# A change to a kernel

A Trainium2 kernel in raw Bass. Each change is traced through the code before it is run; then its result is given, and at the end why.

## The inputs

From the reference program:

~~~python
D_MODEL = 1024
BATCH = 1
SEQ = 256
DEPTH = 4
N_MIXERS = 3
N_FOX_LAYERS = (DEPTH + 2) // 3
N_HGRN_LAYERS = (DEPTH + 1) // 3
N_CONV_LAYERS = DEPTH // 3
FOX_HEADS = 16
FOX_HEAD_DIM = D_MODEL // FOX_HEADS
FOX_BLOCK = 128
FOX_IN_WIDTH = 3 * D_MODEL + FOX_HEADS
FORGET_BIAS_INIT = 1.0
HGRN_EXPAND = 128
HGRN_HEADS = D_MODEL // HGRN_EXPAND
HGRN_KEY_DIM = HGRN_EXPAND
HGRN_VAL_DIM = D_MODEL // HGRN_HEADS
HGRN_KEY_WIDTH = HGRN_HEADS * HGRN_KEY_DIM
HGRN_VAL_WIDTH = HGRN_HEADS * HGRN_VAL_DIM
HGRN_IN_WIDTH = 2 * HGRN_KEY_WIDTH + 2 * HGRN_VAL_WIDTH
HGRN_CHUNK = 64
CONV_WIDTH = 3
N_GROUPS = 4
EXPERTS_PER_GROUP = 8
N_EXPERTS = N_GROUPS * EXPERTS_PER_GROUP
TOP_K = 2
EXPERT_DIM = 256
DEEPNORM_ALPHA = (2 * DEPTH) ** 0.25
DEEPNORM_BETA = (8 * DEPTH) ** -0.25
LN_EPS = 1e-5
RMS_EPS = 1e-6
kernel_name = 'hybrid_fox_hgrn2_shortconv_hmoe_deepnorm'
_drawn_inputs = setup_inputs
def setup_inputs(seed: int = 0) -> dict:
    key = jax.random.key(seed)
    ks = jax.random.split(key, 22)
    d = D_MODEL
    return {
        'x': _normal(ks[0], (BATCH, SEQ, d), 1.0),
        'ln_mix_g': 1.0 + _normal(ks[1], (DEPTH, d), 0.02),
        'ln_mix_b': _normal(ks[2], (DEPTH, d), 0.02),
        'ln_ffn_g': 1.0 + _normal(ks[3], (DEPTH, d), 0.02),
        'ln_ffn_b': _normal(ks[4], (DEPTH, d), 0.02),
        'fox_w_in': _normal(ks[5], (N_FOX_LAYERS, d, FOX_IN_WIDTH), d ** -0.5),
        'fox_b_f': FORGET_BIAS_INIT + _normal(ks[6], (N_FOX_LAYERS, FOX_HEADS), 0.1),
        'fox_w_out': _normal(ks[7], (N_FOX_LAYERS, d, d), d ** -0.5 * DEEPNORM_BETA),
        'hgrn_w_in': _normal(ks[8], (N_HGRN_LAYERS, d, HGRN_IN_WIDTH), d ** -0.5),
        'hgrn_lb_logits': _normal(ks[9], (DEPTH, HGRN_KEY_WIDTH), 0.1),
        'hgrn_norm_g': 1.0 + _normal(ks[10], (N_HGRN_LAYERS, HGRN_VAL_DIM), 0.02),
        'hgrn_w_out': _normal(ks[11], (N_HGRN_LAYERS, HGRN_VAL_WIDTH, d), HGRN_VAL_WIDTH ** -0.5 * DEEPNORM_BETA),
        'conv_w_in': _normal(ks[12], (N_CONV_LAYERS, d, 3 * d), d ** -0.5),
        'conv_w': _normal(ks[13], (N_CONV_LAYERS, CONV_WIDTH, d), CONV_WIDTH ** -0.5),
        'conv_w_out': _normal(ks[14], (N_CONV_LAYERS, d, d), d ** -0.5 * DEEPNORM_BETA),
        'moe_w_group': _normal(ks[15], (DEPTH, d, N_GROUPS), d ** -0.5),
        'moe_b_group': _normal(ks[16], (DEPTH, N_GROUPS), 0.01),
        'moe_w_expert': _normal(ks[17], (DEPTH, d, N_EXPERTS), d ** -0.5),
        'moe_b_expert': _normal(ks[18], (DEPTH, N_EXPERTS), 0.01),
        'moe_w_gate': _normal(ks[19], (DEPTH, N_EXPERTS, d, EXPERT_DIM), d ** -0.5),
        'moe_w_up': _normal(ks[20], (DEPTH, N_EXPERTS, d, EXPERT_DIM), d ** -0.5),
        'moe_w_down': _normal(ks[21], (DEPTH, N_EXPERTS, EXPERT_DIM, d), EXPERT_DIM ** -0.5 * DEEPNORM_BETA),
    }
def setup_inputs(seed=0):
    import zlib
    import numpy as np
    out = dict(_drawn_inputs(seed))
    spreads = {}
    factors = {'fox_b_f': 3.877,
     'hgrn_lb_logits': 6.402,
     'hgrn_norm_g': 7.12,
     'moe_b_group': 8.0,
     'moe_b_expert': 8.0}
    for name, (base, spread) in spreads.items():
        noise = np.random.default_rng([zlib.crc32(name.encode()), seed]).standard_normal(out[name].shape)
        drawn = base * np.exp(spread * noise) if base else spread * noise
        out[name] = __import__('jax').numpy.asarray(drawn.astype(out[name].dtype))
    for name, factor in factors.items():
        out[name] = (out[name] * factor).astype(out[name].dtype)
    return out
~~~

## The kernel

This version passes the check below. Parts that the changes do not touch are left out, as marked.

~~~python
import math
from contextlib import ExitStack
import numpy as np
import concourse.bass as bass
from concourse import mybir
F32 = mybir.dt.float32
I32 = mybir.dt.int32
ACT = mybir.ActivationFunctionType
ALU = mybir.AluOpType
AX = mybir.AxisListType.X
P = 128
D = 1024
KD = D // P
T = 256
TC = T // P
DEPTH = 4
HEADS, HD = 16, 64
HH, HK = 8, 128
CW = 3
NG, EG = 4, 8
NE = NG * EG
ED = 256
FC = ED // P
HB = 512
NH = D // HB
# ... lines 26 to 28 left out
QE = 4
W = P // QE
NQ = NE // QE
NW = T // W
GU = 4
# ... lines 34 to 40 stand in the diff
MORE = (NW - 1) * NQ
FREE = 1
KINDS = [layer % 3 for layer in range(DEPTH)]
IN_UNITS = {0: 6, 1: 8, 2: 6}
WEIGHTS_FIRST = {0: range(4), 1: (2, 3), 2: range(6)}
HGRN_ORDER = [2, 3, 0, 1, 4, 5, 6, 7]
MIX_UNITS = {k: n + NH for k, n in IN_UNITS.items()}
MIX_AT = [sum(MIX_UNITS[KINDS[i]] + NQ * QU for i in range(l)) for l in range(DEPTH)]
MOE_AT = [MIX_AT[l] + MIX_UNITS[KINDS[l]] for l in range(DEPTH)]
PACKED = MOE_AT[-1] + NQ * QU
# ... lines 51 to 65 stand in the diff
    return at, nth
SLOT_OF, NTH = slot_plan()
LEVELS = [64, 32, 16, 8, 4, 2, 1]
NL = len(LEVELS) + 1
DIRECT = 3
NM = NL - DIRECT
def constants():
    i, j = np.arange(P)[:, None], np.arange(P)[None, :]
    parts = {
        "tri": i <= j, "ones": np.ones((P, P)), "strict": i < j,
        "alpha": np.eye(P) * ALPHA,
        "causal": np.concatenate([(j > i) * BIG, np.zeros((P, P)), (j > i) * BIG], 1),
        "iota": np.broadcast_to(np.arange(W) + 1, (P, W)),
        "eps": np.full((P, 1), LN_EPS),
        "rev": np.broadcast_to(EG - np.arange(EG), (P, EG)),
    }
    spans, masks = [], []
    for m in LEVELS:
        block_i, block_j = i // (2 * m), j // (2 * m)
        mid = block_j * 2 * m + m
        later = (j >= mid) & (i >= mid) & (i <= j)
# ... lines 87 to 103 stand in the diff
        self.of = {"A": 0, "V": 0}
        self.user, self.before = {}, {}
    def add(self, key, bank, drainer):
        self.no[key] = len(self.no) + 1
# ... lines 108 to 110 left out
        self.before[key] = self.user.get(bank)
        self.user[bank] = key
    def mark(self, name, banks):
        self.before[name] = [self.user[b] for b in banks if b in self.user]
# ... lines 115 to 188 left out
def build(nc, a, out):
    with ExitStack() as ctx:
        def sb(name, shape, dt=F32):
            return ctx.enter_context(nc.sbuf_tensor(name, shape, dt))
        def sem(name):
            return ctx.enter_context(nc.semaphore(name))
# ... lines 195 to 198 left out
        const = sb("const", [P, CONST.shape[1]])
        work = sb("work", [P, EARLY_AT + EARLY * UNIT])
        extra = work[:, O_AT + TC * D:]
        small = sb("small", [P, 512])
        w_router = sb("w_router", [P, KD, NG + NE])
        b_router = sb("b_router", [P, DEPTH, NG + NE])
        taps = sb("taps", [P, CW, KD])
        most = sb("most", [P, DEPTH], I32)
        psum = ctx.enter_context(nc.psum_tensor("psum", [P, 8, HB], F32))
        def table(name):
            return const[:, CONST_AT[name][0]:CONST_AT[name][1]]
# ... lines 210 to 217 stand in the diff
            if len(shape) == 1:
                return v
            names = "abcd"[:len(shape)]
            spec = f"p ({' '.join(names)}) -> p {' '.join(names)}"
            return v.rearrange(spec, **{k: s for k, s in zip(names[:-1], shape[:-1])})
        qa = region(work, 0, [HEADS, T])
        ka = region(work, 4096, [HEADS, T])
        v_sb = region(work, 8192, [TC, D])
        o_sb = region(work, O_AT, [TC, D])
        cum = region(work, O_AT, [2, T])
# ... lines 228 to 235 stand in the diff
        nmax = region(extra, 1952, [3, TC])
        rsum = region(extra, 1958, [2, TC])
        oT = region(work, 0, [KD, T])
        affine = region(work, EARLY_AT, [2, D])
        qT = region(work, 0, [HH, T])
        kT = region(work, 2048, [HH, T])
        fg = region(work, 4096, [TC, D])
        i_sb = region(work, 6144, [TC, D])
# ... lines 244 to 249 stand in the diff
        square = region(extra, 5888, [TC, P])
        norm_g = region(small, 384, [HK])
        ssq = region(small, 336, [TC, HH])
        ssq_t = region(small, 352, [TC, HH])
        rms = region(small, 368, [TC, HH])
        bT = region(work, 0, [KD, T])
# ... lines 256 to 268 stand in the diff
        lnv = region(small, 30, [TC])
        rstd = region(small, 32, [TC])
        nt = region(small, 34, [TC])
        nmr = region(small, 36, [TC])
        lg = region(small, 40, [TC, NG + NE])
# ... lines 274 to 285 left out
        w2 = region(small, 234, [TC])
        cmax = region(small, 236, [1])
        lb_in_sb = region(small, 240, [DEPTH, KD])
        lb_e = region(small, 272, [DEPTH, KD])
# ... lines 290 to 306 stand in the diff
        bank_filled = sem("bank_filled")
        drained_by = {"A": sem("drained_act"), "V": sem("drained_dve")}
        x_ready, z_ready = [sem(f"x_ready{c}") for c in range(TC)], sem("z_ready")
        nmr_ready, last_ready = sem("nmr_ready"), sem("last_ready")
        var_ready, seed_ready = sem("var_ready"), sem("seed_ready")
        ones_set = sem("ones_set")
        dve_step, act_step = sem("dve_step"), sem("act_step")
        lfz_ready, lfe_ready, lf_ready = sem("lfz_ready"), sem("lfe_ready"), sem("lf_ready")
        nmax_ready, p_ready = sem("nmax_ready"), sem("p_ready")
        fg_ready, log_ready = sem("fg_ready"), sem("log_ready")
        lbx_ready, lbe_ready, diag_ready = sem("lbx_ready"), sem("lbe_ready"), sem("diag_ready")
        sg_ready, qd_ready, kd_ready, sc_ready, ssq_ready, on_ready = (
            sem(n) for n in ("sg_ready", "qd_ready", "kd_ready", "sc_ready", "ssq_ready", "on_ready"))
        ssqe_ready, rms_seed = sem("ssqe_ready"), sem("rms_seed")
        pad_set, y_conv = sem("pad_set"), sem("y_conv")
        dge_ready, ege_ready, picked_ready, most_ready = (sem(n) for n in ("dge_ready", "ege_ready", "picked_ready", "most_ready"))
        cmax_ready = sem("cmax_ready")
        MOE = ("sel_ready", "gathered", "xw_ready", "silu_ready", "h_ready", "hT_filled", "hT_ready",
               "y0_ready", "y1_ready", "sel_made")
        first = {n: sem(f"{n}_1") for n in MOE}
        more = {n: sem(f"{n}_n") for n in MOE + ("combined", "shifted")}
        first["unit_used"], more["unit_used"] = unit_used, sem("unit_used_n")
        more_in = [sem(f"more_in{s}") for s in range(RING)]
        out_written = sem("out_written")
        def spare(sems):
            return FREE if sems is more else 0
        def filled(key):
            return bank_filled, FILLS.no[key]
        def drained(key):
# ... lines 336 to 343 left out
        def moe_used(l, v):
            return unit_used, NQ * QU * l + v + 1
# ... lines 346 to 361 left out
        def _(sp):
            def load(at, *unit):
                if unit == ("mix", 0, 0):
                    for s in range(PARTS):
                        cols = slice(s * UNIT // PARTS, (s + 1) * UNIT // PARTS)
                        sp.dma_start(slot(*unit)[:, cols], a["units"][at][:, cols]).then_inc(
                            part_in[s - 1] if s else unit_in[SLOT_OF[unit]], 16)
                elif unit[0] == "moe" and unit[2] == NQ * QU - 1:
                    for j in range(FC):
                        cols = slice(j * UNIT // FC, (j + 1) * UNIT // FC)
                        sp.dma_start(slot(*unit)[:, cols], a["units"][at][:, cols]).then_inc(
                            half_in if j else unit_in[SLOT_OF[unit]], 16)
                else:
                    sp.dma_start(slot(*unit), a["units"][at]).then_inc(unit_in[SLOT_OF[unit]], 16)
            def mixer(l):
                for m in range(MIX_UNITS[KINDS[l]]):
                    if m >= RING:
                        sp.wait_ge(*mix_used(l, m - RING))
                    elif l:
# ... lines 381 to 394 stand in the diff
                for v in range(NQ * QU):
                    if v < SLOTS:
                        slot_freed(l, v)
                    else:
                        sp.wait_ge(*moe_used(l, v - SLOTS))
                    load(MOE_AT[l] + v, "moe", l, v)
            def load_quad(l, q, u, to, into):
                sp.dma_start(to, a["units"][bass.ds(q * QU + (MOE_AT[l] + u), 1)].rearrange("n p c -> p (n c)")).then_inc(into, 16)
            def experts_more(l, runs):
                sp.wait_ge(unit_used, NQ * QU * (l + 1))
                with sp.Fori(0, NW - 1) as w:
                    with sp.Fori(0, NQ) as q:
# ... lines 407 to 414 stand in the diff
            for l in range(DEPTH):
                mixer(l)
                experts(l)
                runs = more_path(sp, l, runs, experts_more)
                sp.wait_ge(more["unit_used"], runs * (MORE * QU) + FREE)
            for c in range(TC):
                sp.wait_ge(last_ready, 2 * (c + 1))
                sp.dma_start(out[0, c * P:(c + 1) * P, :], x[:, c, :]).then_inc(out_written, 16)
            sp.wait_ge(out_written, 16 * TC)
        @block.gpsimd
        def _(pool):
# ... lines 426 to 433 left out
            def load_last_affine():
                l = DEPTH - 1
                pool.wait_ge(*moe_used(l, [v for v in range(NQ * QU) if SLOT_OF["moe", l, v] == RING][-1]))
                for g, name in enumerate(("ln_ffn_g", "ln_ffn_b")):
                    pool.dma_start(affine[:, g, :], a[name][l].partition_broadcast(P)).then_inc(last_in, 16)
            pool.dma_start(affine_t[:].rearrange("p j g k -> p (j g k)"), a["affine"]).then_inc(affine_in, 16)
            for l in range(DEPTH):
                kind, j = KINDS[l], KINDS[:l].count(KINDS[l])
                if kind == 0:
                    if l:
                        pool.wait_ge(x_ready[1], 4 * l - 2)
                    pool.dma_start(wf, a["fox_w_f"][j].rearrange("(k p) c -> p k c", p=P)).then_inc(wf_in, 16)
                    pool.dma_start(bf, a["fox_b_f"][j].partition_broadcast(P)).then_inc(wf_in, 16)
# ... lines 447 to 449 left out
                if l:
                    pool.wait_ge(*filled(("logits", l - 1)))
# ... lines 452 to 455 left out
                if kind == 0:
                    nc.gpsimd.memset(qa[64:66, :, :], 1.0).then_inc(ones_set, 1)
                    pool.wait_ge(*drained(("f", l)))
                    nc.gpsimd.memset(ka[64:66, :, :], 1.0).then_inc(ones_set, 1)
                    pool.wait_ge(ones_set, 2 * (j + 1))
                    pool.wait_ge(*drained(("cum", l)))
                    pool.dma_start(qa[65:66, :, :], cum[0:HEADS, 0:1, :]).then_inc(cum_in, 16)
                    pool.dma_start(ka[64:65, :, :], cum[0:HEADS, 1:2, :]).then_inc(cum_in, 16)
                elif kind == 1:
                    for h in range(HH):
                        pool.wait_ge(*drained(("E", l, h, TC - 1, 1)))
# ... lines 467 to 476 left out
        def _(pe):
            for s in (first["hT_filled"], more["hT_filled"], more["unit_used"], more["combined"]):
                pe.sem_inc(s, FREE)
            pe.wait_ge(const_in, 16)
            def free(key):
                before = FILLS.before[key]
                for b in before if isinstance(before, list) else [before] if before else []:
                    pe.wait_ge(*drained(b))
# ... lines 485 to 556 left out
            def attention(l, j):
# ... lines 558 to 572 left out
                pe.wait_ge(tables_in, 16)
# ... lines 574 to 579 left out
                pe.wait_ge(*drained(("q", l, 3)))
                pe.wait_ge(*drained(("k", l, 3)))
                pe.wait_ge(*drained(("v", l, 1, 1)))
                pe.wait_ge(cum_in, 32 * (j + 1))
                for h in range(HEADS + 3):
# ... lines 585 to 590 left out
                    if 2 <= h < HEADS + 2:
# ... lines 592 to 594 left out
                        pe.wait_ge(p_ready, j * HEADS + g + 1)
# ... lines 596 to 598 left out
                    if h >= 3:
# ... lines 600 to 602 left out
                        pe.wait_ge(*drained(("PT", l, g)))
# ... lines 604 to 608 left out
                o_transposes(l, lambda c: drained(("O", l, HEADS - 1)))
                free(("z banks", l))
                residual()
                pe.wait_ge(*drained(("oT", l, 1, 0)))
                pe.wait_ge(*drained(("oT", l, 1, 1)))
                output_projection(l, oT)
            def hgrn(l):
# ... lines 616 to 624 left out
                for c in range(TC):
                    for half in range(2):
                        pe.wait_ge(fg_ready, TC * half + c + 1)
                        transposes(("kT", l, c, half),
                                   [fg[:, c, (4 * half + i) * P:(4 * half + i + 1) * P] for i in range(4)])
                for m in range(2):
                    tokens_unit(l, 4 + m, "i", m)
                for m in range(2):
# ... lines 633 to 638 stand in the diff
                        for c in range(TC):
                            for b in range(2):
                                key = ("E", l, h, c, b)
                                free(key)
                                lfh = fg[:, c, h * P:(h + 1) * P]
                                if b == 0 or c == 0:
                                    last = nc.tensor.matmul(bank(key), lfh, spans[:, b * HB:(b + 1) * HB], start=True, stop=True)
                                else:
                                    nc.tensor.matmul(bank(key, 3 * P), lfh, spans[:, HB:HB + 3 * P], start=True, stop=True)
                                    last = nc.tensor.matmul(bank(key, P, 3 * P), lfh, tri, start=True, stop=True)
                                last.then_inc(bank_filled, 1)
                    if 1 <= h <= HH:
# ... lines 651 to 657 left out
                        for c in range(TC):
                            key = ("sc", l, g, c)
                            free(key)
                            for i in range(DIRECT, NL - 1):
                                kk = qk[:, g % 2, c, i, :]
                                nc.tensor.matmul(bank(key, P, (i - DIRECT) * P), kk, kk, start=True, stop=True)
                            for i, m in enumerate(LEVELS[:DIRECT]):
                                for b in range(P // (2 * m)):
                                    at = 2 * m * b
# ... lines 667 to 677 left out
                    if h >= 2:
# ... lines 679 to 681 left out
                        pe.wait_ge(*drained(("X", l, g)))
# ... lines 683 to 691 left out
                pe.wait_ge(*drained(("oT", l, 1, 0)))
                pe.wait_ge(*drained(("oT", l, 1, 1)))
# ... lines 694 to 702 left out
            def gather(sems, n, par, half, to=1):
                pe.wait_ge(sems["sel_made"], n + 1)
                if to == 1:
                    pe.wait_ge(sems["xw_ready"], n * 2 + (half + FREE))
# ... lines 707 to 712 left out
            def quad(sems, n, par, slots, ahead, last_quad):
                pe.wait_ge(sems["h_ready"], n + FREE)
                for u in range(GU):
# ... lines 716 to 720 left out
                    pe.wait_ge(*slots[u][1])
                    w = slots[u][0].rearrange("p (t e k f) -> p e k t f", t=2, e=QE, f=ED)
                    for kk in range(KD // GU):
                        k = u * (KD // GU) + kk
# ... lines 725 to 731 stand in the diff
                    gather(sems, n + 1, 1 - par, 0)
                pe.wait_ge(sems["h_ready"], n + (1 + FREE))
                pe.wait_ge(sems["y1_ready"], n + FREE)
                for i in range(FC):
                    nc.tensor.transpose(psum[:, 3, i * P:(i + 1) * P], h_sb[:, i * P:(i + 1) * P], ident)
                pe.wait_ge(sems["sel_ready"], n + 1)
                for c in range(TC):
                    last = nc.tensor.transpose(psum[:, 3, (FC + c) * P:(FC + c + 1) * P], selg[:, par, c, :], ident)
                last.then_inc(sems["hT_filled"], 1)
                if ahead:
                    gather(sems, n + 1, 1 - par, 1)
                pe.wait_ge(sems["hT_ready"], n + 1)
                pe.wait_ge(sems["y0_ready"], n + FREE)
                def down(h):
                    pe.wait_ge(*slots[GU + h][1])
                    w = slots[GU + h][0].rearrange("p (j e c) -> p e j c", e=QE, j=FC)
                    for j in range(FC):
                        if j and h == NH - 1 and last_quad and sems is first:
                            pe.wait_ge(half_in, 16 * (n // NQ + 1))
                        for e in range(QE):
                            rows = slice(W * e, W * (e + 1))
# ... lines 753 to 755 left out
                def combine(h):
                    pe.wait_ge(sems[("y0_ready", "y1_ready")[h]], n + (1 + FREE))
                    for c in range(TC):
                        last = nc.tensor.matmul(psum[:, 4 + NH * c + h, :], hT[:, FC + c, :], y_sb[:, h * HB:(h + 1) * HB],
                                                start=False, stop=last_quad, skip_group_check=True)
                        if last_quad and sems is first and h == NH - 1:
                            last.then_inc(z_ready, 1)
# ... lines 763 to 828 left out
        def _(act):
# ... lines 830 to 837 left out
            def scaled(j, k, dst, src):
                return nc.scalar.activation(dst, src, ACT.Identity, scale=affine_t[:, j, 0, k:k + 1], bias=affine_t[:, j, 1, k:k + 1])
            def x_drains(j):
                for half in range(2):
# ... lines 842 to 846 left out
                    for i in range(4):
                        ins = scaled(j, 4 * half + i, xT[:, 4 * half + i, 0:P], bank(key, P, i * P))
# ... lines 849 to 869 left out
            def attention(l, j):
# ... lines 871 to 876 left out
                for m in range(4):
                    key = ("q", l, m)
                    act.wait_ge(*filled(key))
                    for s in range(2):
                        ins = nc.scalar.activation(qa[0:HD, 4 * m + s:4 * m + s + 3:2, :],
                                                   psum[HD * s:HD * (s + 1), FILLS.bank[key], :].rearrange("p (m t) -> p m t", m=2),
                                                   ACT.Copy, scale=HD ** -0.5)
                    ins.then_inc(drained_by["A"], 1)
# ... lines 885 to 890 left out
                for h in range(HEADS + 2):
                    if h >= 2:
                        drain(("PT", l, h - 2), pT[:, h % 2, :], bank(("PT", l, h - 2), 3 * P))
                    if h < HEADS:
                        act.wait_ge(nmax_ready, j * HEADS + h + 1)
                        for c in range(TC):
                            cols = slice(0, P) if c == 0 else slice(P, 3 * P)
                            e = sm[:, h % 3, cols]
                            ins = nc.scalar.activation(e, e, ACT.Exp, scale=-1.0,
                                                       bias=nmax[:, h % 3, c:c + 1], accum_out=psums[:, h, c:c + 1])
                        ins.then_inc(p_ready, 1)
                o_drains(l)
            def hgrn(l):
# ... lines 904 to 907 left out
                for h in range(NH):
                    key, cols = ("lb", l, h), slice(h * HB, (h + 1) * HB)
                    act.wait_ge(*filled(key))
# ... lines 911 to 914 left out
                for c in range(TC):
                    for half in range(2):
                        key = ("kT", l, c, half)
                        drain(key, kT[:, 4 * half:4 * half + 4, c * P:(c + 1) * P],
# ... lines 919 to 926 left out
                for h in range(HH + 2):
# ... lines 928 to 935 left out
                    if h >= 2:
                        g = h - 2
                        act.wait_ge(*filled(("pv", l, g)))
                        act.wait_ge(ssq_ready, g)
                        for c in range(TC):
                            ins = nc.scalar.activation(square[:, c, :], bank(("pv", l, g), P, c * P), ACT.Square,
                                                       accum_out=ssq[:, c, g:g + 1])
                        ins.then_inc(ssq_ready, 1)
# ... lines 944 to 947 left out
                for name, to in (("b", bT), ("c", zT[:, :, CW - 1:PADT])):
                    for m in range(4):
                        drain((name, l, m), to[:, 2 * m:2 * m + 2, :], bank((name, l, m)).rearrange("p (m t) -> p m t", m=2))
# ... lines 951 to 957 stand in the diff
                nc.scalar.activation(silu_g, psum[:, 0, 0:ED], ACT.Silu).then_inc(sems["silu_ready"], 1)
                if ahead:
                    tokens(l, sems, n + 1, 1 - par, 0)
                    tokens(l, sems, n + 1, 1 - par, 1)
                act.wait_ge(sems["unit_used"], n * QU + (QU + spare(sems)))
                nc.scalar.activation(y_sb[:, HB:D], psum[:, 3, :], ACT.Copy).then_inc(sems["y1_ready"], 1)
            def experts(l):
                tokens(l, first, l * NQ, 0, 0)
                tokens(l, first, l * NQ, 0, 1, 2)
# ... lines 967 to 971 left out
            def experts_more(l, runs):
                with act.Fori(0, NW - 1) as w:
                    with act.Fori(0, NQ) as q:
                        n = runs * MORE + w * NQ + q
# ... lines 976 to 978 left out
            act.wait_ge(affine_in, 16)
            for sems in (first, more):
                act.sem_inc(sems["xw_ready"], FREE)
                act.sem_inc(sems["y1_ready"], FREE)
# ... lines 983 to 990 stand in the diff
                    attention(l, KINDS[:l].count(0))
                elif KINDS[l] == 1:
                    hgrn(l)
# ... lines 994 to 1006 left out
        def _(dve):
            v = nc.vector
            steps = [0]
            def step(ins):
                steps[0] += 1
                ins.then_inc(dve_step, 1)
# ... lines 1013 to 1015 left out
            def x_drains(j):
                for half in range(2):
                    key = ("xT", j, 1, half)
                    dve.wait_ge(*filled(key))
# ... lines 1020 to 1023 left out
                    for i in range(4):
                        k = 4 * half + i
                        ins = v.tensor_scalar(xT[:, k, P:T], bank(key, P, i * P), affine_t[:, j, 0, k:k + 1],
                                              affine_t[:, j, 1, k:k + 1], ALU.mult, ALU.add)
                    ins.then_inc(drained_by["V"], 1)
            def o_drains(l):
                for c in range(TC):
                    key = ("oT", l, c, 1)
                    dve.wait_ge(*filled(key))
# ... lines 1033 to 1039 left out
            def norm(j):
                z = [[psum[:, 4 + NH * c + h, :] for h in range(NH)] for c in range(TC)]
                def statistics(c):
                    dve.wait_ge(z_ready, TC * j + c + 1)
# ... lines 1044 to 1062 left out
                if j == 2 * DEPTH - 1:
                    dve.wait_ge(last_in, 32)
                    for c in range(TC):
                        statistics(c)
                        for h in range(NH):
                            ins = v.scalar_tensor_tensor(out=x[:, c, h * HB:(h + 1) * HB], in0=z[c][h], scalar=mv[:, c, 0:1],
# ... lines 1069 to 1089 left out
            def attention(l, j):
                key = ("f", l)
                dve.wait_ge(wf_in, 32 * (j + 1))
                dve.wait_ge(*filled(key))
                v.tensor_tensor(lf_z, bank(key, TC * HEADS).rearrange("p (c h) -> p c h", c=TC),
                                bf.unsqueeze(1).to_broadcast([P, TC, HEADS]), ALU.add).then_inc(drained_by["V"], 1)
                dve.wait_ge(*drained(key))
# ... lines 1097 to 1100 left out
                for m in range(4):
                    key = ("k", l, m)
                    dve.wait_ge(*filled(key))
                    for s in range(2):
                        ins = v.tensor_copy(ka[0:HD, 4 * m + s:4 * m + s + 3:2, :],
                                            psum[HD * s:HD * (s + 1), FILLS.bank[key], :].rearrange("p (m t) -> p m t", m=2))
                    ins.then_inc(drained_by["V"], 1)
                key = ("cum", l)
                dve.wait_ge(*filled(key))
                c16 = psum[0:HEADS, FILLS.bank[key], 0:T]
                v.tensor_copy(cum[0:HEADS, 0, :], c16)
                v.tensor_scalar(cum[0:HEADS, 1, :], c16, -1.0, None, ALU.mult).then_inc(drained_by["V"], 1)
                if l == 0:
                    lower_bounds()
                for h in range(HEADS + 3):
                    if h < HEADS:
                        key = ("S", l, h)
                        dve.wait_ge(*filled(key))
                        if h >= 3:
                            dve.wait_ge(*filled(("PT", l, h - 3)))
                        s = sm[:, h % 3, :]
                        v.tensor_tensor(s, causal, bank(key, 3 * P), ALU.subtract).then_inc(drained_by["V"], 1)
                        dve.wait_ge(*drained(key))
                        v.tensor_reduce(nmax[:, h % 3, 0:1], s[:, 0:P], AX, ALU.min)
                        v.tensor_reduce(nmax[:, h % 3, 1:2], s[:, P:3 * P], AX, ALU.min).then_inc(nmax_ready, 1)
                    if h >= 3:
                        g = h - 3
                        key = ("O", l, g)
                        dve.wait_ge(p_ready, j * HEADS + g + 1)
                        step(v.reciprocal(rsum[:, g % 2, :], psums[:, g, :]))
                        dve.wait_ge(*filled(key))
                        for c in range(TC):
                            ins = v.tensor_scalar(o_sb[:, c, g * HD:(g + 1) * HD], bank(key, HD, c * P + (g % 2) * HD),
                                                  rsum[:, g % 2, c:c + 1], None, ALU.mult)
                        ins.then_inc(drained_by["V"], 1)
# ... lines 1136 to 1147 left out
            def hgrn(l):
# ... lines 1149 to 1151 left out
                for h in range(NH):
                    for c in range(TC):
                        f, cols = fg[:, c, h * HB:(h + 1) * HB], slice(h * HB, (h + 1) * HB)
                        dve.wait_ge(*drained(("fg", l, h, c)))
                        dve.wait_ge(*drained(("lb", l, h)))
                        step(v.tensor_tensor(f, f, lbs[:, 1, cols], ALU.mult))
                        v.tensor_tensor(f, f, lbs[:, 0, cols], ALU.add).then_inc(fg_ready, 1)
                dve.wait_ge(norm_in, 16)
                for h in range(NH):
                    for c in range(TC):
                        g = sg_sb[:, c, h * HB:(h + 1) * HB].rearrange("p (h v) -> p h v", v=HK)
# ... lines 1163 to 1168 stand in the diff
                        for i, m in enumerate(LEVELS):
                            e = qk[:, h % 2, :, i, :].rearrange("p c (b s m) -> p c b s m", s=2, m=m)[:, :, :, 1, :]
                            q = qT[:, h, :].rearrange("p (c b s m) -> p c b s m", c=TC, s=2, m=m)[:, :, :, 1, :]
                            v.tensor_tensor(e, e, q, ALU.mult)
                        e = qk[:, h % 2, 1, NL - 1, :]
                        v.tensor_tensor(e, e, qT[:, h, P:T], ALU.mult).then_inc(qd_ready, 1)
                    if 1 <= h <= HH:
                        g = h - 1
                        for c in range(TC):
                            dve.wait_ge(sc_ready, TC * g + c)
                            key = ("sc", l, g, c)
                            dve.wait_ge(*filled(key))
# ... lines 1181 to 1183 left out
                            dve.wait_ge(*filled(("dg", l, g)))
                            ins = v.tensor_tensor(masked[:, NM - 1, :], bank(("dg", l, g), P, c * P), ident, ALU.mult)
                            if c == TC - 1:
                                ins.then_inc(drained_by["V"], 1)
                                dve.wait_ge(*drained(("dg", l, g)))
                            else:
                                step(ins)
                                dve.wait_ge(*drained(key))
                            v.tensor_reduce(scT[:, g % 2, c, :], masked.rearrange("p i t -> p t i"), AX,
                                            ALU.add).then_inc(sc_ready, 1)
                    if h >= 2:
                        g = h - 2
                        key = ("pv", l, g)
                        dve.wait_ge(*filled(key))
# ... lines 1198 to 1201 left out
                dve.wait_ge(*drained(key))
# ... lines 1203 to 1210 left out
            def convolution(l):
                dve.wait_ge(taps_in, 16 * CW)
                dve.wait_ge(pad_set, 1)
                for m in range(4):
                    key = ("h", l, m)
                    two = slice(2 * m, 2 * m + 2)
                    dve.wait_ge(*drained(("c", l, m)))
                    dve.wait_ge(*filled(key))
# ... lines 1219 to 1221 left out
                    dve.wait_ge(*drained(key))
                    for w in range(CW):
                        for k in (2 * m, 2 * m + 1):
                            z, tap = zT[:, k, w:w + T], taps[:, w, k:k + 1]
                            if w == 0:
                                ins = v.tensor_scalar(yT[:, k, :], z, tap, None, ALU.mult)
                            else:
                                ins = v.scalar_tensor_tensor(out=yT[:, k, :], in0=z, scalar=tap, in1=yT[:, k, :],
# ... lines 1230 to 1232 left out
            def first_best(*searches):
                for part in range(5):
                    for of, n, largest, at, ranks, onehot in searches:
                        if part == 0:
                            ins = v.tensor_reduce(largest, of, AX, ALU.max)
                        elif part == 1:
                            ins = v.tensor_tensor(ranks, of, over(largest, n), ALU.is_equal)
                        elif part == 2:
                            back = rev[:, 0:n].unsqueeze(1).unsqueeze(1).to_broadcast([P, TC, of.shape[2], n])
                            ins = v.tensor_tensor(ranks, ranks, back, ALU.mult)
                        elif part == 3:
                            ins = v.tensor_reduce(at, ranks, AX, ALU.max)
                        else:
                            ins = v.tensor_tensor(onehot, ranks, over(at, n), ALU.is_equal)
# ... lines 1247 to 1298 left out
            def quad(sems, n, ahead):
# ... lines 1300 to 1306 left out
                v.tensor_copy(y_sb[:, 0:HB], psum[:, 2, :]).then_inc(sems["y0_ready"], 1)
# ... lines 1308 to 1317 left out
            def experts_more(l, runs):
                dve.wait_ge(z_ready, TC * (2 * l + 2))
                with dve.Fori(0, NW - 1) as w:
                    v.tensor_scalar(rank, rank, float(-W), None, ALU.add).then_inc(more["shifted"], 1)
# ... lines 1322 to 1331 left out
            dve.wait_ge(affine_in, 16)
# ... lines 1333 to 1351 left out
def packed(inputs):
# ... lines 1353 to 1355 left out
    for l in range(DEPTH):
# ... lines 1357 to 1367 left out
        both = moe[:, :GU].reshape(NQ, GU, P, 2, QE, KD // GU, ED)
        for t, name in enumerate(("moe_w_gate", "moe_w_up")):
            both[:, :, :, t] = inputs[name][l].reshape(NQ, QE, GU, KD // GU, P, ED).transpose(0, 2, 4, 1, 3, 5)
        moe[:, :GU] = both.reshape(NQ, GU, P, UNIT)
        moe[:, GU:] = inputs["moe_w_down"][l].reshape(NQ, QE, FC, P, NH, HB).transpose(0, 4, 3, 2, 1, 5).reshape(NQ, NH, P, UNIT)
    return units
def packed_affine(inputs):
    rows = [[inputs[f"ln_{sub}_{name}"][l] for name in "gb"] for l in range(DEPTH) for sub in ("mix", "ffn")]
    return np.ascontiguousarray(np.asarray(rows, np.float32).reshape(2 * DEPTH, 2, KD, P).transpose(3, 0, 1, 2).reshape(P, -1))
# ... lines 1377 to 1385 stand in the diff
    aps = {n: nc.dram_tensor(f"in_{n}", v.shape, mybir.dt.from_np(v.dtype), kind="ExternalInput").ap() for n, v in arrays.items()}
    out = nc.dram_tensor("out", (1, T, D), F32, kind="ExternalOutput").ap()
    build(nc, aps, out)
    r = run_bass_kernel_spmd(nc, [{f"in_{n}": v for n, v in arrays.items()}], core_ids=[0])
    return r.results[0]["out"]
~~~

## The check

Each version is built for the chip and then run in the instruction-level simulator with its race detector on. The run must end, and the outputs must be finite and agree with the reference within bounds. A version can fail by a data race, a semaphore race, a deadlock, NaN or inf, wrong values, a read of memory that it has not written, or a refusal by the build. The simulator fills memory that was never written with NaN and refuses most reads of bytes that still belong to an earlier tile.

## Change 1, to the kernel above

~~~diff
--- before.py
+++ after.py
@@ -34,7 +34,7 @@
 QU = GU + FC
 UNIT = 4096
 RING = 6
-EARLY = 3
+EARLY = 5
 SLOTS = RING + EARLY
 PARTS = 4
 WINDOW_LIMIT = W
@@ -51,15 +51,17 @@
 def slot_plan():
     at, nth, held = {}, {}, [0] * SLOTS
     order = list(range(RING))
-    early = list(range(RING, SLOTS))
+    e0, e1, e2, e3, e4 = range(RING, SLOTS)
     def put(unit, slot):
         held[slot] += 1
         at[unit], nth[unit] = slot, held[slot]
     for l in range(DEPTH):
         for m in range(MIX_UNITS[KINDS[l]]):
             put(("mix", l, m), order[m % RING])
-        r = {0: [2, 3, 4, 5, "e", 0, 1], 1: [4, 5, 0, 1, "e", 2, 3], 2: ["e", 2, 3, 4, 5, 0, 1]}[KINDS[l]]
-        cycle = [s for k in r for s in ((early[-1:] + early[:-1] if KINDS[l] == 0 else early) if k == "e" else [order[k]])]
+        r = [order[k] for k in range(RING)]
+        cycle = {0: r[2:] + [e3, e4, e0, e2, e1] + r[:2],
+                 1: r[4:] + r[:2] + [e0, e1, e2, e3, e4] + r[2:4],
+                 2: [e1, e2, e3, e4] + r[2:] + [r[0], e0, r[1]]}[KINDS[l]]
         for v in range(NQ * QU):
             put(("moe", l, v), cycle[v % SLOTS])
         order = [s for s in (cycle * 2)[NQ * QU % SLOTS:][:SLOTS] if s < RING]
@@ -87,17 +89,17 @@
         earlier = (j < mid) & (i > j) & (i < mid)
         spans.append(later | earlier)
         masks.append((block_i == block_j) & (i < mid) & (j >= mid))
-    parts["spans"] = np.concatenate(spans + [i > j], 1)
-    parts["masks"] = np.concatenate([sum(masks[:DIRECT + 1])] + masks[DIRECT + 1:], 1)
     parts["ident"] = np.eye(P)
     at, n = {}, 0
     for name, a in parts.items():
         at[name] = (n, n + a.shape[1])
         n += a.shape[1]
-    return np.concatenate([np.asarray(a, np.float32) for a in parts.values()], 1), at
-CONST, CONST_AT = constants()
-EARLY_AT = 6160
-O_AT = EARLY_AT + UNIT
+    tables = np.concatenate(spans + [i > j] + [sum(masks[:DIRECT + 1])] + masks[DIRECT + 1:], 1).astype(np.float32)
+    return np.concatenate([np.asarray(a, np.float32) for a in parts.values()], 1), at, tables
+CONST, CONST_AT, TABLES = constants()
+EARLY_AT = 4688
+O_AT = 10240
+TABLES_AT = EARLY_AT + (EARLY - 1) * UNIT
 class Fills:
     def __init__(self):
         self.no, self.bank, self.drainer, self.count = {}, {}, {}, {}
@@ -210,8 +212,6 @@
         ident, ones, tri, strict = (table(n) for n in ("ident", "ones", "tri", "strict"))
         ln_eps = table("eps")
         alpha_i, causal, iota, rev = (table(n) for n in ("alpha", "causal", "iota", "rev"))
-        spans = table("spans")
-        masks = const[:, CONST_AT["masks"][0]:CONST_AT["ident"][1]]
         def region(t, at, shape):
             n = int(np.prod(shape))
             v = t[:, at:at + n]
@@ -228,8 +228,8 @@
         lf = region(work, O_AT + 512, [TC, HEADS])
         lf_t = region(work, O_AT + 544, [TC, HEADS])
         lf_z = region(work, O_AT + 576, [TC, HEADS])
-        wf = region(work, 5568, [KD, HEADS])
-        bf = region(work, 5696, [HEADS])
+        wf = region(work, 4544, [KD, HEADS])
+        bf = region(work, 4672, [HEADS])
         sm = region(extra, 0, [3, 384])
         pT = region(extra, 1152, [2, 384])
         psums = region(extra, 1920, [HEADS, TC])
@@ -244,6 +244,8 @@
         sg_sb = region(work, 8192, [TC, D])
         lbs = region(work, O_AT, [2, D])
         lb_diag = region(work, 6144, [KD, P])
+        tables = region(work, TABLES_AT, [TABLES.shape[1]])
+        spans, masks = tables[:, 0:NL * P], tables[:, NL * P:]
         qk = region(extra, 0, [2, TC, NL, P])
         masked = region(extra, 4096, [NM, P])
         scT = region(extra, 5120, [2, 3, P])
@@ -256,13 +258,13 @@
         PADT = T + CW - 1
         zT = region(work, 2048, [KD, PADT])
         yT = region(work, 2048 + KD * PADT, [KD, T])
-        xw = region(work, 0, [2, KD, P])
-        sel = region(work, 2048, [2, TC, P])
-        selg = region(work, 2560, [2, TC, P])
-        silu_g = region(work, 3072, [ED])
-        h_sb = region(work, 3328, [ED])
-        hT = region(work, 3584, [FC + TC, P])
-        y_sb = region(work, 4096, [D])
+        xw = region(work, 0, [KD, P])
+        sel = region(work, 1024, [2, TC, P])
+        selg = region(work, 1536, [2, TC, P])
+        silu_g = region(work, 2048, [ED])
+        h_sb = region(work, 2304, [ED])
+        hT = region(work, 2560, [FC + TC, P])
+        y_sb = region(work, 3072, [D])
         stats = region(small, 0, [TC, 2, 6])
         mv = region(small, 24, [TC, 2])
         ve = region(small, 28, [TC])
@@ -290,17 +292,17 @@
         lb_m = region(small, 304, [KD])
         lb_s = region(small, 312, [KD])
         lb_v = region(small, 320, [KD])
-        picked = region(work, 5120, [TC, NE])
-        gates = region(work, 5184, [TC, NE])
-        rank = region(work, 5248, [TC, NE])
-        a1 = region(work, 5312, [TC, NE])
-        a2 = region(work, 5376, [TC, NE])
-        le = region(work, 5440, [TC, NE])
-        ranks = region(work, 5504, [TC, NE])
+        picked = region(work, 4096, [TC, NE])
+        gates = region(work, 4160, [TC, NE])
+        rank = region(work, 4224, [TC, NE])
+        a1 = region(work, 4288, [TC, NE])
+        a2 = region(work, 4352, [TC, NE])
+        le = region(work, 4416, [TC, NE])
+        ranks = region(work, 4480, [TC, NE])
         const_in, b_in, w_r_in, wf_in, taps_in, lb_in, cum_in, norm_in = (
             sem(n) for n in ("const_in", "b_in", "w_r_in", "wf_in", "taps_in", "lb_in", "cum_in", "norm_in"))
         x_in = [sem(f"x_in{c}") for c in range(TC)]
-        affine_in, last_in, tables_in = sem("affine_in"), sem("last_in"), sem("tables_in")
+        affine_in, last_in, tables_in, spans_in = (sem(n) for n in ("affine_in", "last_in", "tables_in", "spans_in"))
         unit_in = [sem(f"unit_in{s}") for s in range(SLOTS)]
         part_in, half_in = [sem(f"part_in{s}") for s in range(1, PARTS)], sem("half_in")
         unit_used, half_ready = sem("unit_used"), sem("half_ready")
@@ -381,14 +383,19 @@
                         before = [v for v in range(NQ * QU) if SLOT_OF["moe", l - 1, v] == SLOT_OF["mix", l, m]][-1]
                         sp.wait_ge(*moe_used(l - 1, before))
                     load(MIX_AT[l] + m, "mix", l, m)
+                    if KINDS[l] == 1 and m == RING - 1:
+                        sp.wait_ge(*moe_used(l - 1, NQ * QU - 1))
+                        sp.dma_start(tables, a["tables"]).then_inc(spans_in, 16)
             def slot_freed(l, v):
                 s = SLOT_OF["moe", l, v]
                 if s < RING:
                     sp.wait_ge(*mix_used(l, [m for m in range(MIX_UNITS[KINDS[l]]) if SLOT_OF["mix", l, m] == s][-1]))
-                elif KINDS[l] == 1:
+                elif KINDS[l] == 1 or (KINDS[l] == 0 and s == RING + 1):
                     sp.wait_ge(*filled(("oT", l, TC - 1, 1)))
-                elif KINDS[l] == 0 and s < SLOTS - 1:
-                    sp.wait_ge(*filled(("O", l, HEADS - 1) if s == RING else ("oT", l, TC - 1, 1)))
+                elif KINDS[l] == 0 and s in (RING, RING + 2):
+                    sp.wait_ge(*filled(("O", l, HEADS - 1)))
+                elif KINDS[l] == 2 and s == RING:
+                    sp.wait_ge(z_ready, TC * (2 * l + 1))
                 elif l:
                     sp.wait_ge(*moe_used(l - 1, NQ * QU - 1))
             def experts(l):
@@ -407,8 +414,8 @@
                         sp.wait_ge(more["unit_used"], runs * (MORE * QU) + w * (NQ * QU) + q * QU + FREE)
                         for u in range(QU):
                             load_quad(l, q, u, ring[:, u, :], more_in[u])
-            tables = CONST_AT["ident"][0]
-            sp.dma_start(const[:, tables:], a["const"][:, tables:]).then_inc(const_in, 16)
+            first_const = CONST_AT["ident"][0]
+            sp.dma_start(const[:, first_const:], a["const"][:, first_const:]).then_inc(const_in, 16)
             for c in range(TC):
                 sp.dma_start(x[:, c, :], a["x"][0, c * P:(c + 1) * P, :]).then_inc(x_in[c], 16)
             runs = 0
@@ -633,6 +640,7 @@
                     tokens_unit(l, 6 + m, "g", m)
                 pe.wait_ge(*drained(("q", l, 3)))
                 pe.wait_ge(log_ready, 4)
+                pe.wait_ge(spans_in, 16)
                 pe.wait_ge(*drained(("i", l, 1, 1)))
                 for h in range(HH + 2):
                     if h < HH:
@@ -725,7 +733,7 @@
                         for e in range(QE):
                             rows = slice(W * e, W * (e + 1))
                             last = nc.tensor.matmul(psum[rows, 0, :].rearrange("p (t f) -> p t f", t=2),
-                                                    xw[:, par, k, rows], w[:, e, kk],
+                                                    xw[:, k, rows], w[:, e, kk],
                                                     start=(k == 0), stop=(k == KD - 1))
                     last.then_inc(sems["unit_used"], 1)
                 if ahead:
@@ -951,7 +959,7 @@
             def tokens(l, sems, n, par, half, at=1):
                 act.wait_ge(sems["gathered"], n * 2 + half + 1)
                 for i in range(4):
-                    ins = scaled(2 * l, 4 * half + i, xw[:, par, 4 * half + i, :], psum[:, at, i * P:(i + 1) * P])
+                    ins = scaled(2 * l, 4 * half + i, xw[:, 4 * half + i, :], psum[:, at, i * P:(i + 1) * P])
                 ins.then_inc(sems["xw_ready"], 1)
             def quad(l, sems, n, par, ahead):
                 act.wait_ge(sems["unit_used"], n * QU + (GU + spare(sems)))
@@ -983,8 +991,8 @@
             nc.scalar.preload_act_table_set("natural_log_exp_and_others")
             x_drains(-1)
             act.wait_ge(part_in[-1], 16)
-            tables = CONST_AT["ident"][0]
-            act.dma_start(const[:, 0:tables], a["const"][:, 0:tables]).then_inc(tables_in, 16)
+            first_const = CONST_AT["ident"][0]
+            act.dma_start(const[:, 0:first_const], a["const"][:, 0:first_const]).then_inc(tables_in, 16)
             runs = 0
             for l in range(DEPTH):
                 if KINDS[l] == 0:
@@ -1163,6 +1171,7 @@
                         dve.wait_ge(*drained(("g", l, h, c)))
                         v.tensor_tensor(g, g, norm_g.unsqueeze(1).to_broadcast([P, 4, HK]), ALU.mult).then_inc(sg_ready, 1)
                 dve.wait_ge(sg_ready, 4)
+                dve.wait_ge(spans_in, 16)
                 for h in range(HH + 2):
                     if h < HH:
                         dve.wait_ge(*drained(("E", l, h, TC - 1, 1)))
@@ -1377,9 +1386,10 @@
 def kernel(**inputs):
     import concourse.bacc as bacc
     from concourse.bass_utils import run_bass_kernel_spmd
-    nc = bacc.Bacc("TRN2", target_bir_lowering=False, num_devices=1)
+    nc = bacc.Bacc("TRN2", target_bir_lowering=False, num_devices=1, dynamic_dma_scratch_size=4096)
     arrays = {n: np.ascontiguousarray(inputs[n]) for n in INS}
     arrays["const"] = CONST
+    arrays["tables"] = TABLES
     arrays["affine"] = packed_affine(inputs)
     arrays["units"] = packed({n: np.asarray(v) for n, v in inputs.items()})
     arrays["fox_w_f"] = np.ascontiguousarray(np.asarray(inputs["fox_w_in"])[:, :, 3 * D:])
~~~

### Trace

1. Hunks in order.
- `EARLY` goes 3→5, so `SLOTS` is 11 and `work` is resized.
- `slot_plan`: new cycles with e0..e4 (slots 6..10).
- `constants`: spans and masks leave `const` for `TABLES`. `EARLY_AT` 4688, `O_AT` 10240, `TABLES_AT` 21072.
- Old `spans`/`masks` views removed; `wf` moves to 4544 and `bf` to 4672.
- New `tables`, `spans`, `masks` views in `work`.
- MoE buffers repacked into 0..4096; `xw` becomes single-buffered.
- Router buffers move to 4096..4544; semaphore `spans_in` is added.
- SP: tables load after mixer unit 5 of the kind 1 layer; new `slot_freed` rules.
- `first_const` renames on two queues.
- PE and DVE wait on `spans_in`; `xw` index loses `par` on PE and ACT.
- DMA scratch becomes 4096; the `tables` input is added.

2. Slot addresses, in float columns of `work`: e0 4688..8784, e1 8784..12880, e2 12880..16976, e3 16976..21072, e4 21072..25168. `extra` starts at `O_AT + TC * D` = 10240 + 2048 = 12288. The old layout had e0 6160..10256, e1 10256..14352, e2 14352..18448 and `extra` at 12304.

3. Space. `work` is 25168 × 4 = 100672 bytes. `const` holds 128·4 + 384 + 32 + 1 + 8 + 128 = 1065 columns, 4260 bytes. `small` is 2048, `w_router` 1152, `b_router` 576, `taps` 96, `most` 16. The declarations of x, xT, ring and affine_t are left out; their uses suggest 8192, 8192, 98304 and 512. That sums to 224020. The Trainium skill gives 224 KiB = 229376 active bytes per partition; less 4096 of scratch this is 225280. About 1260 bytes remain, so it appears to fit, subject to the unseen lines. Whether the smaller scratch holds every Pool DMA's descriptors is not shown by the printed code.

4. The plan. Kind 0: r2 r3 r4 r5 e3 e4 e0 e2 e1 r0 r1, eleven entries. Kind 1: r4 r5 r0 r1 e0..e4 r2 r3, eleven. Kind 2: e1..e4 r2..r5 r0 e0 r1, eleven. There are 48 MoE units, 48 % 11 = 4, and each rotated cycle still contains six ring slots. A load with v ≥ 11 waits for `moe_used(l, v - SLOTS)`, the same slot's previous occupant; v = 11 waits for v = 0, v = 47 for v = 36. No cycle of waits appears.

5. Does the single `xw` get overwritten while PE reads it? ACT's `quad` opens with `act.wait_ge(sems["unit_used"], n * QU + (GU + spare(sems)))`. The fourth gate/up unit's last matmul supplies that count, after all `xw[:, k, rows]` reads of quad n. `tokens(l, sems, n + 1, ...)` comes only later on that queue. For n = 0 the bound is 4, for n = 7 it is 46, the fourth unit each time. The write-after-read closes. PE's arrival wait lies in lines 716 to 720, which are left out.

6. Repacked buffers. `xw` 0..1024, `sel` ..1536, `selg` ..2048, `silu_g` ..2304, `h_sb` ..2560, `hT` ..3072, `y_sb` ..4096, router tables 4096..4544, `wf` 4544..4672, `bf` 4672..4688. These are disjoint and end exactly at e0. `wf` lies inside `ka` (4096..8192), but the f product and `bf` are consumed before `drained(("f", l))`, and DVE's k copies follow that wait in its own program.

7. Tables. They occupy 21072..22608, inside e4. In the HGRN layer `extra` ends at 12288 + 6144 = 18432, so nothing else there overlaps. SP waits `moe_used(l - 1, NQ * QU - 1)` before loading, so layer 0's last use of e4 is finished. PE and DVE each wait `spans_in` ≥ 16, once, and only layer 1 is kind 1. e4's next load waits for `("oT", l, 1, 1)`, which follows every score and hence every mask read. `masks` is 1536 − 1024 = 512 columns, four blocks, as built by `sum(masks[:4])` and three more.

8. Kind 2: `zT` is 2048..4112 and `yT` 4112..6160, touching e0 only. e0 waits `z_ready` ≥ `TC * (2 * l + 1)` = 10 for l = 2, the count after the mixer's projection for both token tiles. e1..e4 wait for the previous layer's last unit. Closed. The last affine at 4688..6736 waits on the final user of slot `RING`, which is still e0.

9. Kind 0 now, layer 0. Attention's `extra` regions: `sm` 12288..13440, `pT` 13440..14208, `psums` 14208..14240, `nmax` 14240..14246, `rsum` 14246..14250. All but the head of `sm` lie in e2. Which wait guards e2 (slot 8 = `RING + 2`)? The line is `elif KINDS[l] == 0 and s in (RING, RING + 2): sp.wait_ge(*filled(("O", l, HEADS - 1)))`. So the load is issued once PE has filled head 15's O.

10. Are all those bytes dead by then? `sm`, `pT` and `nmax` are: head 15's O needs the transposes and the copied `pT`, which follow its exponentials. `rsum` differs. For g = 15 DVE runs `step(v.reciprocal(rsum[:, g % 2, :], psums[:, g, :]))`, then `dve.wait_ge(*filled(key))` with key `("O", l, 15)`, and only then `v.tensor_scalar(o_sb..., bank(key, ...), rsum[:, g % 2, c:c + 1], ...)` for c = 0 and 1. DVE and SP thus wait for the very same `bank_filled` value. From that point DVE reads `rsum` at columns 14248 and 14249, and the DMA writes 12880..16976 over them.

11. Could an earlier SP wait order it? SP's sequence is r2..r5 (mixer units 2..5, used before the heads), e3 and e4 (no wait at l = 0), e0 (the same O wait), e2. None is an event after DVE's `drained(("O", 0, 15))`. PE's O matmuls do not consume `rsum` either, so even the reciprocal's write at 14248 has no printed edge to this DMA. In the old layout `rsum` was at 14262..14266, inside old e1, which waited for `("oT", l, TC - 1, 1)`; that fill follows DVE's drain because `o_transposes` takes `drained(("O", l, HEADS - 1))`. The new code gives that wait to slot `RING + 1` alone. That e0's load is queued ahead merely delays e2; the Trainium skill states that issue order on DMA queues does not order completions, and it gives no order at all against DVE.

12. e0 under the same wait covers `ka` 4688..8192 and `v_sb` 8192..8784; PE's S and O matmuls were their last readers, and they precede the fill. e1 covers `o_sb` and waits for oT. Both hold.

13. Weighing: the unordered pair is the e2 weight DMA against DVE's `rsum` reads (and reciprocal write) for head 15, met first in layer 0 and again in layer 3. It exists on any schedule, whatever the timing, so the race detector should report it before any wrong value reaches the output. Space and the scratch size are lesser, unseen risks. The forecast is a data race.

Verdict before the run: it fails with a data race (chance of passing: 6 in 100).

### Result

The version failed with a data race.

~~~text
RaceCondition: Single-core race (core 0)
WRITE(work) without proper synchronization with prior op READ(work) which is DVE instruction #113, but this WRITE is only synchronized with DVE instructions through #105. The current op is SDMA packets on HWDGE queue of SP (qSPDynamicHW) engines 0,1,2,3,4,5,6,7,8,9,10,11,12,13,14,15 (#21 on engine 0).
Prior Instruction I-8328 : DVE TensorScalarPtr wait:S[bank_filled]>=65 out=[dt.float32@work_set+11136:[[25168, 128], [1, 64]]] in=[dt.float32@psum_set+512:[[4096, 128], [1, 64]], dt.float32@work_set+14246:[[25168, 128], [1, 1]]] op0=AluOpType.mult reverse0=False op1=AluOpType.bypass reverse1=False apply_transpose=False is_tensor_scalar_addr=False is_scalar_tensor_tensor=False is_tensor_tensor_scan=False negate_second_output=False 
Current Instruction I-81 :  SP DMACopy wait:S[bank_filled]>=66 out=[dt.float32@work_set+12880:[[25168, 128], [1, 4096]]] in=[dt.float32@in_units_set+7864320:[[4096, 128], [1, 4096]]] queue=qSPDynamicHW mode=Copy oob_is_err=True cce_op=AluOpType.bypass single_packet=False ant_dge_precooked=True  update:S[unit_in8]+=16
~~~

## Trying a fix

Steps 9 to 11 found it. The READ, `bank_filled>=65` at 14246, is head 14's `rsum[:, 0, 0:1]`. The SP DMACopy at 12880 is e2's load, waiting 66. DVE is known through #105, not #113. Only e2 needs `drained(("O", l, HEADS - 1))`; e0's readers are PE's.

~~~diff
--- before.py
+++ after.py
@@ -393,6 +393,8 @@
                 elif KINDS[l] == 1 or (KINDS[l] == 0 and s == RING + 1):
                     sp.wait_ge(*filled(("oT", l, TC - 1, 1)))
-                elif KINDS[l] == 0 and s in (RING, RING + 2):
+                elif KINDS[l] == 0 and s == RING:
                     sp.wait_ge(*filled(("O", l, HEADS - 1)))
+                elif KINDS[l] == 0 and s == RING + 2:
+                    sp.wait_ge(*drained(("O", l, HEADS - 1)))
                 elif KINDS[l] == 2 and s == RING:
                     sp.wait_ge(z_ready, TC * (2 * l + 1))
~~~

Head 15's last `tensor_scalar` signals the drain after every `rsum` read and reciprocal write, in layers 0 and 3. DVE has by then waited for head 15's O fill, which covers PE's reads of `pT`. DVE needs nothing from e2 before that drain, so no deadlock arises, and no space is added. What remains is a later fault that the first one hid, in the single `xw`, the tables or the small DMA scratch. A pass is likely. Chance of passing: 83 in 100.

The patched version passed the check.

The pass confirms that the race is gone in the simulator; the patched version was not run on a chip. The patch cures the fault, since DVE's last reads of `rsum` and `psums` now precede the load of e2. It gives up that load's overlap with head 15's drain. The wait of `RING + 1` on `("oT", l, TC - 1, 1)` would also serve, but comes later. The run tested the repacked buffers and the 4096 scratch only together.

## Why change 1 failed

A DMA that writes bytes must be ordered after their last reads and writes; the load of e2 was not, as the code and the message show. Before the change `rsum` lay in old e1, whose load waited for `("oT", l, TC - 1, 1)`, itself behind `drained(("O", l, HEADS - 1))`. On a chip nothing orders the failing version's pair either, so expert weights could replace a reciprocal row sum; not run.

The trace in hindsight. Steps 9 to 11 decided it.

Step 13 is too narrow: "The unordered pair is the e2 weight DMA against DVE's `rsum` reads (and reciprocal write) for head 15". The reported pair is head 14's, and head 15's is a second one. Step 10 looked at g = 15 alone. It also passed over `psums`, 14208..14240 in e2, which DVE's reciprocal reads; no printed edge ties head 15's read to its O fill either, and `drained` of head 15 covers it too.

The other numbers recount: 224020 bytes, 48 % 11 = 4, 46, 10, and `rsum` at 14246..14250.

Step 3 rested on unseen declarations and on an unknown scratch need; the failing version built and ran as far as the race, and the patched version passed the check, so the space doubt is settled for the simulator. Step 5 left PE's arrival wait to unprinted lines.

To carry over. When prefetch slots are moved over live scratch, list for each slot every buffer inside it and make its load wait for an event that is ordered after the last read and the last write of each. A matmul fill that the reading engine itself still waits for before that read is not such an event.
